# A change to a kernel

A Trainium2 kernel in Tile. Each change is traced through the code before it is run; then its result is given, and at the end why.

## The inputs

From the reference program:

~~~python
D_MODEL = 1024
BATCH = 1
SEQ = 1024
DEPTH = 1
MEM_LEN = 256
RET_HEADS = 8
RET_DK = 64
RET_DV = 64
RET_CHUNK = 128
RET_WIDTH = RET_HEADS * RET_DV
RET_THETA_BASE = 10000.0
DIFF_HEADS = 4
DIFF_DQK = 64
DIFF_DV = 2 * DIFF_DQK
DIFF_WIDTH = DIFF_HEADS * DIFF_DV
Q_BLOCK = 128
MIX_WIDTH = RET_WIDTH + DIFF_WIDTH
RET_QK_COLS = RET_HEADS * RET_DK
DIFF_QK_COLS = DIFF_HEADS * 2 * DIFF_DQK
IN_SIZES = (RET_QK_COLS, RET_QK_COLS, RET_WIDTH, RET_WIDTH, DIFF_QK_COLS, DIFF_QK_COLS, DIFF_WIDTH)
IN_COLS = 2 * RET_QK_COLS + 2 * RET_WIDTH + 2 * DIFF_QK_COLS + DIFF_WIDTH
XATTN_HEADS = 4
XATTN_DH = D_MODEL // XATTN_HEADS
FFN_HIDDEN = -(-(8 * D_MODEL) // (3 * 256)) * 256
EPS = 1e-6
kernel_name = "hymba_retention_diffattn_memxattn_swiglu"
_drawn_inputs = setup_inputs
def setup_inputs(seed: int = 0) -> dict:
    key = jax.random.key(seed)
    ks = jax.random.split(key, 24)
    f32 = jnp.float32
    def w(k, shape, fan_in):
        return jax.random.normal(k, shape, f32) * (fan_in ** -0.5)
    def gain(k, shape):
        return 1.0 + 0.02 * jax.random.normal(k, shape, f32)
    L = DEPTH
    return {
        "x": jax.random.normal(ks[0], (BATCH, SEQ, D_MODEL), f32),
        "mem": jax.random.normal(ks[1], (BATCH, MEM_LEN, D_MODEL), f32),
        "norm_mix": gain(ks[2], (L, D_MODEL)),
        "w_in": w(ks[3], (L, D_MODEL, IN_COLS), D_MODEL),
        "diff_q_gain": gain(ks[4], (L, DIFF_DQK)),
        "diff_k_gain": gain(ks[5], (L, DIFF_DQK)),
        "diff_lambda": 0.1 * jax.random.normal(ks[6], (L, 4, DIFF_DQK), f32),
        "diff_subln": gain(ks[7], (L, DIFF_DV)),
        "group_scale": gain(ks[8], (L, MIX_WIDTH)),
        "w_out": w(ks[9], (L, MIX_WIDTH, D_MODEL), MIX_WIDTH),
        "norm_x": gain(ks[10], (L, D_MODEL)),
        "norm_mem": gain(ks[11], (L, D_MODEL)),
        "xq": w(ks[12], (L, D_MODEL, D_MODEL), D_MODEL),
        "xkv": w(ks[13], (L, D_MODEL, 2 * D_MODEL), D_MODEL),
        "xq_gain": gain(ks[14], (L, XATTN_DH)),
        "xk_gain": gain(ks[15], (L, XATTN_DH)),
        "xo": w(ks[16], (L, D_MODEL, D_MODEL), D_MODEL),
        "norm_ffn": gain(ks[17], (L, D_MODEL)),
        "w_gate": w(ks[18], (L, D_MODEL, FFN_HIDDEN), D_MODEL),
        "w_up": w(ks[19], (L, D_MODEL, FFN_HIDDEN), D_MODEL),
        "w_down": w(ks[20], (L, FFN_HIDDEN, D_MODEL), FFN_HIDDEN),
    }
def setup_inputs(seed=0):
    import zlib
    import numpy as np
    out = dict(_drawn_inputs(seed))
    spreads = {}
    factors = {'diff_q_gain': 6.183,
     'diff_k_gain': 5.316,
     'diff_subln': 5.216,
     'group_scale': 4.805,
     'norm_x': 8.0,
     'norm_mem': 8.0,
     'xq_gain': 8.0,
     'xk_gain': 8.0,
     'norm_ffn': 13.698}
    for name, (base, spread) in spreads.items():
        noise = np.random.default_rng([zlib.crc32(name.encode()), seed]).standard_normal(out[name].shape)
        drawn = base * np.exp(spread * noise) if base else spread * noise
        out[name] = __import__('jax').numpy.asarray(drawn.astype(out[name].dtype))
    for name, factor in factors.items():
        out[name] = (out[name] * factor).astype(out[name].dtype)
    return out
~~~

## The kernel

This version passes the check below. Parts that the changes do not touch are left out, as marked.

~~~python
from contextlib import ExitStack, nullcontext
import numpy as np
import concourse.bacc as bacc
import concourse.bass as bass
import concourse.tile as tile
from concourse import bass_utils, mybir
F32 = mybir.dt.float32
F32R = mybir.dt.float32r
I32 = mybir.dt.int32
AF = mybir.ActivationFunctionType
ALU = mybir.AluOpType
AX = mybir.AxisListType
P = 128
S = 1024
D = 1024
NT = 8
KB = 8
M = 256
HID = 2816
NH = HID // P
EPS = 1e-6
MAGIC = 0x5F3759DF
NP = NH // 2
G_MIX, G_MEM, G_GS, G_SUB, G_DQ, G_DK, G_XQ, G_XK = 0, 8, 16, 24, 25, 26, 27, 29
NG = 31
U_RET, U_DIF, U_OUT, U_KV, U_XQ, U_XO, U_GU, U_DN = 0, 16, 28, 36, 52, 60, 68, 112
NU = 134
NW, NST, NT4, NH1, NH5, LEAD = 9, 3, 6, 12, 8, 4
AT_R = (0, 2, 3, 5)
AT_D = (0, 2, 3)
def body(ctx, tc, a, out):
    nc = tc.nc
    pin = [False]
    class Engine:
        def __init__(self, eng):
            self.eng = eng
        def __getattr__(self, name):
            f = getattr(self.eng, name)
            def call(*args, **kw):
                r = f(*args, **kw)
                return tc.keep_in_program_order(r) if pin[0] else r
            return call
    ve, sc, gp, sp = (Engine(e) for e in (nc.vector, nc.scalar, nc.gpsimd, nc.sync))
    class pe:
        @staticmethod
        def matmul(*args, **kw):
            return tc.keep_in_program_order(nc.tensor.matmul(*args, **kw))
        @staticmethod
        def transpose(*args, **kw):
            return tc.keep_in_program_order(nc.tensor.transpose(*args, **kw))
    cp = ctx.enter_context(tc.tile_pool(name="const", bufs=1))
    big = ctx.enter_context(tc.tile_pool(name="big", bufs=2))
    stp = ctx.enter_context(tc.tile_pool(name="stp", bufs=NST))
    up = ctx.enter_context(tc.tile_pool(name="up", bufs=NW))
    kvp = ctx.enter_context(tc.tile_pool(name="kvp", bufs=2))
    tp4 = ctx.enter_context(tc.tile_pool(name="tp4", bufs=NT4))
    sm = ctx.enter_context(tc.tile_pool(name="sm", bufs=2))
    drp = ctx.enter_context(tc.tile_pool(name="drp", bufs=1, space=bass.MemoryType.DRAM))
    ps_mm = ctx.enter_context(tc.tile_pool(name="ps_mm", bufs=2, space=bass.MemoryType.PSUM))
    ps_s = ctx.enter_context(tc.tile_pool(name="ps_s", bufs=2, space=bass.MemoryType.PSUM))
    ps_ms = ctx.enter_context(tc.tile_pool(name="ps_ms", bufs=2, space=bass.MemoryType.PSUM))
    def t4(name, dt=F32):
        return tp4.tile([P, 1024], dt, tag="t4", name=name)
    def kv8(name, dt=F32):
        return kvp.tile([P, 2, 1024], dt, tag="kv", name=name)
    def mm(name):
        return ps_mm.tile([P, 512], F32, tag="mm", name=name)
    def ms(name):
        return ps_ms.tile([P, 512], F32, tag="ms", name=name)
    def s2(name):
        return ps_s.tile([P, 1024], F32, tag="S", name=name)
    def small(n, tag, name):
        return sm.tile([P, n], F32, tag=tag, name=name)
    def bc(ap, n):
        return ap.unsqueeze(2).broadcast_to([ap.shape[0], ap.shape[1], n])
    def low(eng, dst, src, hi):
        if eng is gp and len(dst.shape) == 2:
            for c in cut4(dst.shape[1]):
                eng.tensor_tensor(out=dst[:, c], in0=src[:, c], in1=hi[:, c].bitcast(F32), op=ALU.subtract)
            return
        eng.tensor_tensor(out=dst, in0=src, in1=hi.bitcast(F32), op=ALU.subtract)
    def cut4(n):
        return [slice(c, min(n, c + 256)) for c in range(0, n, 256)]
    def raw(name):
        return stp.tile([P, 1024], F32, tag="st", name=name)
    ntp_ = [None]
    def unit(i, name, eng=None, pool=None, heng=None, stage=raw, pin=False):
        st = stage(f"st_{name}")
        sp.dma_start(st, a["w"][i])
        if pool is ntp_[0] and pool is not None:
            t = pool.tile([P, 2, 1024], F32R, tag="nt", name=f"u_{name}")
            hi, lo = t[:, 0], t[:, 1]
        else:
            hi, lo = ((pool or up).tile([P, 1024], F32R, tag="w", name=f"u{x}_{name}") for x in "hl")
        if heng is None:
            c = sc.copy(hi, st)
            if pin:
                tc.keep_in_program_order(c)
        else:
            heng.tensor_copy(hi, st)
        low(eng or gp, lo, st, hi)
        return hi, lo
    def mm3(ps, pairs, start=True, stop=True, **kw):
        n = len(pairs)
        for i, ((lh, ll), (rh, rl)) in enumerate(pairs):
            pe.matmul(ps, lh, rh, start=start and i == 0, stop=False, **kw)
            pe.matmul(ps, lh, rl, start=False, stop=False, **kw)
            pe.matmul(ps, ll, rh, start=False, stop=stop and i == n - 1, **kw)
    def mmf(ps, pairs):
        n = len(pairs)
        for i, (l, r) in enumerate(pairs):
            pe.matmul(ps, l, r, start=i == 0, stop=i == n - 1)
    def rsqrt(ss, n, mean, name, src=None):
        src = ss if src is None else src
        xh = small(32, "rs_x", f"rx_{name}")[:, :n]
        y = small(32, "rs_y", f"ry_{name}")[:, :n]
        w = small(32, "rs_w", f"rw_{name}")[:, :n]
        ve.tensor_scalar(out=xh, in0=src, scalar1=-0.5 * mean, scalar2=-0.5 * EPS, op0=ALU.mult, op1=ALU.add)
        ve.tensor_scalar(out=ss, in0=src, scalar1=mean, scalar2=EPS, op0=ALU.mult, op1=ALU.add)
        ve.tensor_scalar(out=y.bitcast(I32), in0=ss.bitcast(I32), scalar1=1, scalar2=None,
                         op0=ALU.logical_shift_right)
        ve.tensor_scalar(out=y.bitcast(I32), in0=y.bitcast(I32), scalar1=-1, scalar2=MAGIC,
                         op0=ALU.mult, op1=ALU.add)
        for it in range(3):
            if n == 1:
                ve.scalar_tensor_tensor(out=w, in0=y, scalar=xh, in1=y, op0=ALU.mult, op1=ALU.mult)
            else:
                ve.tensor_tensor(out=w, in0=y, in1=y, op=ALU.mult)
                ve.tensor_tensor(out=w, in0=w, in1=xh, op=ALU.mult)
            dst = ss if it == 2 else y
            ve.scalar_tensor_tensor(out=dst, in0=w, scalar=1.5, in1=y, op0=ALU.add, op1=ALU.mult)
    def halves(name):
        return [big.tile([P, KB, 2, 512], F32R, tag="A", name=f"{name}{h}") for h in range(2)]
    def tok(hv, k, t):
        ap = hv[t // 4]
        o = (t % 4) * P
        return ap[:, k, 0, o:o + P], ap[:, k, 1, o:o + P]
    p1 = ExitStack()
    c1 = p1.enter_context(tc.tile_pool(name="c1", bufs=1))
    h1p = p1.enter_context(tc.tile_pool(name="h1p", bufs=NH1))
    h5p = p1.enter_context(tc.tile_pool(name="h5p", bufs=NH5))
    uqp = p1.enter_context(tc.tile_pool(name="uqp", bufs=4))
    t4p = p1.enter_context(tc.tile_pool(name="t4p", bufs=3))
    def h1(name, dt=F32):
        return h1p.tile([P, 256], dt, tag="h1", name=name)
    def t4b(name):
        return t4p.tile([P, 1024], F32, tag="t4b", name=name)
    def h5(name):
        return h5p.tile([P, P], F32, tag="h5", name=name)
    def const(pool, name, shape, eng=sc):
        t = pool.tile(list(shape), F32, tag=name, name=name)
        eng.dma_start(t, a[name])
        return t
    gains = const(cp, "gains", (P, NG))
    lam_t = c1.tile([P, 384], F32, tag="lam", name="lam_t")
# ... lines 156 to 159 left out
    def load_part(kind, g, i):
        if kind == "r":
            return unit(U_RET + 4 * g + i, f"r{g}_{i}", eng=gp, pool=up if i else uqp, pin=True)
        return unit(U_DIF + 3 * g + i, f"d{g}_{i}", pool=uqp if i == 0 else up, pin=True)
    xst, xnt = {}, {}
    def load_xT(q, j, stage):
        st = stage(f"xs{q}_{j}")
        xst[q, j] = st.rearrange("p (k t) -> p k t", k=4)
        sp.dma_start(xst[q, j], a["xT"][:, 4 * j:4 * j + 4, 256 * q:256 * q + 256])
        if q > 1:
            g = bc(gains[:, G_MIX + 4 * j:G_MIX + 4 * j + 4], 256)
            for i in range(4):
                tc.keep_in_program_order(gp.tensor_tensor(out=xst[q, j][:, i:i + 1], in0=xst[q, j][:, i:i + 1],
                                                          in1=g[:, i:i + 1], op=ALU.mult))
    def load_x(t, stage):
        xnt[t] = stage(f"x_{t}")
        sp.dma_start(xnt[t], a["x"][t])
    def split_x(q, j):
        s3 = xst.pop((q, j))
        hv, o = xT[q // 2], 256 * (q % 2)
# ... lines 180 to 190 left out
    rstd = cp.tile([P, NT], F32, tag="rstd", name="rstd")
    rstd2 = cp.tile([P, NT], F32, tag="rstd2", name="rstd2")
    def token_norm(q):
        for t in (2 * q, 2 * q + 1):
            xt = xnt.pop(t)
            sc.activation(xt, xt, AF.Square, accum_out=rstd[:, t:t + 1])
        sl = rstd[:, 2 * q:2 * q + 2]
        with tc.high_priority():
            rsqrt(sl, 2, 1.0 / D, f"x{q}")
        ve.tensor_tensor(out=rstd2[:, 2 * q:2 * q + 2], in0=sl, in1=sl, op=ALU.mult)
# ... lines 201 to 205 left out
    ones = const(cp, "ones", (P, 3))
# ... lines 207 to 222 left out
    gx = cp.tile([P, 11], F32, tag="gx", name="gx")
    ve.tensor_scalar(out=gx[:, 0:4], in0=gains[:, G_GS:G_GS + 4], scalar1=0.5, scalar2=None, op0=ALU.mult)
    ve.tensor_scalar(out=gx[:, 4:8], in0=gains[:, G_GS + 4:G_GS + 8], scalar1=gains[:, G_SUB:G_SUB + 1],
                     scalar2=0.8, op0=ALU.mult, op1=ALU.mult)
    ve.tensor_scalar(out=gx[:, 8:9], in0=gains[:, G_DK:G_DK + 1], scalar1=0.125, scalar2=None, op0=ALU.mult)
    ve.tensor_scalar(out=gx[:, 9:11], in0=gains[:, G_XK:G_XK + 2], scalar1=1.0 / 16, scalar2=None, op0=ALU.mult)
    ve.tensor_tensor(out=gx[:, 9:11], in0=gx[:, 9:11], in1=gains[:, G_XQ:G_XQ + 2], op=ALU.mult)
    Rs = []
    for i in range(2):
        r = c1.tile([P, P], F32, tag=f"R{i}", name=f"R{i}")
        gp.memset(r, 0.0)
        Rs.append(r)
    mix_d = drp.tile([KB, P, S], F32, tag="mix", name="mix_d")
# ... lines 236 to 254 left out
    pend2, pend3 = [], []
    def cols(u, k, n, o=0, w=None):
        kk = 1024 // n
        b = n * (k % kk) + o
        w = n if w is None else w
        hi, lo = u[k // kk]
        return hi[:, b:b + w], lo[:, b:b + w]
    class Ret:
        def __init__(self, g, w):
            self.g, self.w = g, w
            self.msk = c1.tile([P, 2, P], F32, tag="msk", bufs=2, name=f"msk{g}")
            sp.dma_start(self.msk, a["msk"][:, g])
            self.xi = c1.tile([P, P], F32, tag="xi", bufs=2, name=f"xi{g}")
            sp.dma_start(self.xi, a["xi"][:, g])
            self.o, self.rg = t4b(f"ro{g}"), t4b(f"rg{g}")
            self.st = {}
        def gemm(self, t, i):
            if i == 0:
                self.ps = mm(f"g_r{self.g}_{t}")
            g, ps = self.g, self.ps
            mm3(ps, [(tok(xT, k, t), cols(self.w, k, 512)) for k in (2 * i, 2 * i + 1)], start=i == 0, stop=i == 3)
            if i < 3:
                return
            A, B, qk, v = (h1(f"r{x}{g}_{t}") for x in "ABqv")
            v = v[:, 0:P]
            self.st[t] = qk, v
            r32 = lambda ap: ap.rearrange("p (a b) -> p a b", b=32)
            src = r32(ps[:, 0:256])
            cosb = tab[:, t, 0:1, :].broadcast_to([P, 8, 32])
            sinb = tab[:, t, 1:2, :].broadcast_to([P, 8, 32])
            A, B, dst = r32(A), r32(B), r32(qk)
            ve.tensor_tensor(out=A, in0=src, in1=cosb, op=ALU.mult)
            ve.tensor_tensor(out=B, in0=src, in1=sinb, op=ALU.mult)
            gp.tensor_tensor(out=dst[:, 0::2, :], in0=A[:, 0::2, :], in1=B[:, 1::2, :], op=ALU.subtract)
            gp.tensor_tensor(out=dst[:, 1::2, :], in0=A[:, 1::2, :], in1=B[:, 0::2, :], op=ALU.add)
            sc.activation(v, ps[:, 256:384], AF.Copy, scale=rstd[:, t:t + 1])
            sc.activation(self.rg[:, t * P:t * P + P], ps[:, 384:512], AF.Copy, scale=rstd[:, t:t + 1])
        def e1(self, n):
            pass
# ... lines 294 to 310 left out
        def m2(self, n):
            nm = f"{self.g}_{n}"
            qk, v = self.st[n]
            self.sk = sk = s2(f"rsk{nm}")
            for h in range(2):
                q = slice(64 * h, 64 * h + 64)
                pe.matmul(sk[:, 512 * h:512 * h + P], self.kT[q, :], self.qT[q, :], start=True, stop=True)
            if n < NT - 1:
                pe.matmul(sk[:, 128:256], self.kz, v, start=True, stop=True)
            self.scm = h1(f"rsc{nm}").rearrange("p (h c) -> p h c", h=2)
            ve.tensor_tensor(out=self.scm, in0=sk.rearrange("p (h c) -> p h c", h=2)[:, :, 0:P], in1=self.msk,
                             op=ALU.mult)
# ... lines 323 to 351 left out
            def f0(last):
                sqs.append(t4(f"rsq{g}"))
                sc.activation(sqs[0], o, AF.Square)
                ve.tensor_reduce(out=ss, in_=p64(sqs[0]), axis=AX.X, op=ALU.add)
            def f1(last):
                sc.activation(sqs[0], rg, AF.Tanh, scale=0.5)
                rsqrt(ss, 16, 1.0 / 64, f"r{g}")
            def f2(last):
                ve.scalar_tensor_tensor(out=rg, in0=sqs[0], scalar=1.0, in1=rg, op0=ALU.add, op1=ALU.mult)
                for c in cut4(1024):
                    gp.tensor_tensor(out=rg[:, c], in0=rg[:, c], in1=o[:, c], op=ALU.mult)
            def f3(last):
                ve.tensor_tensor(out=p64(o), in0=p64(rg), in1=bc(ss, 64), op=ALU.mult)
            fins.extend([f0, f1, f2, f3] + to_mix(o, g, gx[:, g:g + 1]))
    class Diff:
        def __init__(self, g, w):
            self.g, self.w = g, w
            self.kT = kv8(f"dkT{g}", F32R)
            self.kv = kvp.tile([P, NT, 2 * P], F32, tag="kv", name=f"dkv{g}")
            self.o = t4b(f"do{g}")
            self.q, self.ks, self.ss = {}, {}, {}
# ... lines 373 to 390 left out
        def kvgemm(self, t, k0, k1):
            if k0 == 0:
                self.ps = mm(f"kv{self.g}_{t}")
            mm3(self.ps[:, 0:256], [(tok(xT, k, t), cols(self.w[1:], k, 256)) for k in range(k0, k1)],
                start=k0 == 0, stop=k1 == KB)
        def gemm(self, t, i):
            if t % 2 == 0:
                if i < 2:
                    self.qgemm(t // 2, i)
                    return
                k0, k1 = 4 * (i - 2), 4 * (i - 1)
            else:
                k0, k1 = 2 * i, 2 * i + 2
            self.kvgemm(t, k0, k1)
            if i == 3:
                sc.copy(self.kv[:, t, :], self.ps[:, 0:256])
                self.ks[t] = self.kv[:, t, 0:P]
        def e1(self, t):
# ... lines 409 to 414 left out
            ss = sm.tile([P, 4], F32, tag="dss", bufs=6, name=f"dsm{nm}")
# ... lines 416 to 427 left out
        def e3(self, t):
            tp = ms(f"dkt{self.g}_{t}")
            pe.transpose(tp[:, 0:P], self.ks.pop(t), ident)
            dst = slice(P * t, P * t + P)
            gk = gx[:, 8:9]
            sc.activation(self.kT[:, 0, dst], tp[:, 0:P], AF.Copy, scale=gk)
            ve.scalar_tensor_tensor(out=self.kT[:, 1, dst], in0=tp[:, 0:P], scalar=gk,
                                    in1=self.kT[:, 0, dst].bitcast(F32), op0=ALU.mult, op1=ALU.subtract)
        def m1(self, i):
# ... lines 437 to 442 left out
            nmx, Z, rz, cf = (sm.tile([P, 2], F32, tag=x, bufs=3, name=f"{x}{nm}") for x in ("nmx", "Z", "rz", "cf"))
# ... lines 444 to 469 left out
            late2.append(lambda: self.m2(i, p0))
            late3.append(lambda: self.m3(i, rz))
        def m2(self, i, p0):
            nm = f"{self.g}_{i}"
            self.aT = t4(f"aT{nm}")
            for b in range(0, i + 1, 4):
                tp = ms(f"pt{nm}_{b}")
                nb = min(4, i + 1 - b)
                for j in range(nb):
                    pe.transpose(tp[:, j * P:j * P + P], p0[:, (b + j) * P:(b + j + 1) * P], ident)
                dst = self.aT[:, b * P:(b + nb) * P]
                if (b // 4 + i) % 2:
# ... lines 482 to 484 left out
        def m3(self, i, rz):
            av = ms(f"av{self.g}_{i}")
            mmf(av[:, :P], [(self.aT[:, j * P:j * P + P], self.kv[:, j, P:2 * P]) for j in range(i + 1)])
            sc.activation(self.o[:, i * P:i * P + P], av[:, :P], AF.Copy, scale=rz[:, 0:1])
            if i == NT - 1:
                self.finish()
        def finish(self):
            g, o = self.g, self.o
            ss = small(16, "ss16", f"doss{g}")[:, :8]
            def f0(last):
                sq = t4(f"dosq{g}")
                sc.activation(sq, o, AF.Square)
                ve.tensor_reduce(out=ss, in_=sq.rearrange("p (a d) -> p a d", d=P), axis=AX.X, op=ALU.add)
            def f1(last):
                rsqrt(ss, 8, 1.0 / P, f"do{g}")
            def f2(last):
                o3 = o.rearrange("p (a d) -> p a d", d=P)
                ve.tensor_tensor(out=o3, in0=o3, in1=bc(ss, P), op=ALU.mult)
            fins.extend([f0, f1, f2] + to_mix(o, 4 + g, gx[:, 4 + g:5 + g]))
    class Mem:
        def __init__(self):
            self.h, self.l = ([t4(f"memT{x}{i}", F32R) for i in range(2)] for x in "hl")
            for j in range(2):
                st = raw(f"memTs{j}")
                sp.dma_start(st, a["memT"][:, 4 * j:4 * j + 4, :].rearrange("p k t -> p (k t)"))
                for i in range(4):
                    k = 4 * j + i
                    gm = gains[:, G_MEM + k:G_MEM + k + 1]
                    sl = slice(256 * i, 256 * i + 256)
                    sc.activation(self.h[j][:, sl], st[:, sl], AF.Copy, scale=gm)
                    ve.scalar_tensor_tensor(out=self.l[j][:, sl], in0=st[:, sl], scalar=gm,
                                            in1=self.h[j][:, sl].bitcast(F32), op0=ALU.mult, op1=ALU.subtract)
            self.rm = cp.tile([P, 2], F32, tag="rm", name="rm")
            for t in range(2):
                mt = t4(f"mem{t}")
                sp.dma_start(mt, a["mem"][t])
                sc.activation(mt, mt, AF.Square, accum_out=self.rm[:, t:t + 1])
            rsqrt(self.rm, 2, 1.0 / D, "m")
            self.kn = kv8("kn")
            self.vx = kv8("vx")
            self.ssk = small(8, "ssk", "ssk")
            self.u = {}
        def load(self, c):
            if c < 8:
                self.u[c] = [unit(U_KV + 2 * c + i, f"kv{c}_{i}", eng=ve, pool=up if i else uqp, pin=c < 1) for i in range(2)]
        def gemm(self, c, i):
            t, h = divmod(i, 2)
            if i == 0:
                self.load(c + 2)
                load_mix(c)
            if h == 0:
                self.ps = mm(f"xkv_{c}_{t}")
            ps = self.ps
            b = lambda k: slice(256 * (k % 4) + t * P, 256 * (k % 4) + t * P + P)
            mm3(ps[:, 0:256], [((self.h[k // 4][:, b(k)], self.l[k // 4][:, b(k)]), cols(self.u[c], k, 256))
                               for k in range(4 * h, 4 * h + 4)], start=h == 0, stop=h == 1)
            if h == 0:
                return
            dst = (self.kn if c < 4 else self.vx)[:, t, 256 * (c % 4):256 * (c % 4) + 256]
            sc.activation(dst, ps[:, 0:256], AF.Copy, scale=self.rm[:, t:t + 1])
            if c < 4:
                sq = h1(f"ksq{c}_{t}")
                sc.activation(sq, dst, AF.Square, accum_out=self.ssk[:, 4 * t + c:4 * t + c + 1])
            if t == 0:
                return
            split_mix()
            if c == 3:
                rsqrt(self.ssk, 8, 1.0 / 256, "kx")
                for j in range(2):
                    k3 = self.kn[:, j].rearrange("p (h d) -> p h d", d=256)
                    ve.tensor_tensor(out=k3, in0=k3, in1=bc(self.ssk[:, 4 * j:4 * j + 4], 256), op=ALU.mult)
    fins, late2, late3 = [], [], []
    objs, ws = {}, {0: w0}
    mem = None
    def item(n):
        if n >= 64:
            return mem, n - 64
        gi = n // NT
        if gi not in objs:
            kind, g = order[gi]
            objs[gi] = (Ret if kind == "r" else Diff)(g, ws[gi])
        return objs[gi], n % NT
    def call(name, n):
        if 0 <= n < 64:
            o, t = item(n)
            getattr(o, name)(t)
    def gemm(n, parts=range(4)):
        for i in parts:
            o, t = item(n)
            if i == 0 and NT <= n < 56:
                gi = n // NT + 1
                kind = order[gi][0]
                at = AT_R if kind == "r" else AT_D
                if t in at:
                    j = at.index(t)
                    ws.setdefault(gi, []).append(load_part(*order[gi], j))
            o.gemm(t, i)
    kord = [g + (4 if kind == "d" else 0) for kind, g in order]
    mixs = []
    def load_mix(i):
        if i < len(kord) - 1:
            kb = kord[i]
            st = t4(f"mixs{kb}")
            sp.dma_start(st, mix_d[kb])
            mixs.append((kb, st))
    def split_mix():
        if mixs:
            kb, st = mixs.pop(0)
            for h in range(2):
                sl = slice(512 * h, 512 * h + 512)
                sc.copy(mixT[h][:, kb, 0, :], st[:, sl])
                low(ve, mixT[h][:, kb, 1, :], st[:, sl], mixT[h][:, kb, 0, :])
    def run_fin(last=False):
        if fins:
            fins.pop(0)(last)
    def drain(lst):
        todo = list(lst)
        lst.clear()
        for f in todo:
            f()
# ... lines 605 to 620 left out
    neglam = cp.tile([P, 1], F32, tag="neglam", name="neglam")
    tc.keep_in_program_order(ve.tensor_tensor(out=lp, in0=lamv[:, 0::2, :], in1=lamv[:, 1::2, :], op=ALU.mult))
    ve.tensor_reduce(out=lsum, in_=lp, axis=AX.X, op=ALU.add)
    sc.activation(lsum, lsum, AF.Exp)
    ve.tensor_tensor(out=neglam, in0=lsum[:, 1:2], in1=lsum[:, 0:1], op=ALU.subtract)
    ve.tensor_scalar(out=neglam, in0=neglam, scalar1=-0.2, scalar2=None, op0=ALU.add)
# ... lines 627 to 667 left out
    kn, vx = mem.kn, mem.vx
    p1.close()
    p2 = ExitStack()
    bp = p2.enter_context(tc.tile_pool(name="bp", bufs=1))
    xr2 = [bp.tile([P, 2, D], F32, tag="B", bufs=4, name=f"xr{t}") for t in range(4)]
    xr = [xr2[t // 2][:, t % 2] for t in range(NT)]
    xnp = p2.enter_context(tc.tile_pool(name="xnp", bufs=2))
    hfp = p2.enter_context(tc.tile_pool(name="hfp", bufs=2))
    ntp = ntp_[0] = p2.enter_context(tc.tile_pool(name="ntp", bufs=2))
    def xnp_tile(name):
        return xnp.tile([P, 1024], F32, tag="xn", name=name)
    def normed(t, grow, name, pool=None):
        r = small(1, "rn", f"r_{name}")
        xn = (pool or xnp_tile)(f"xn_{name}")
        sc.activation(xn, xr[t], AF.Square, accum_out=r)
        rsqrt(r, 1, 1.0 / D, name)
        ve.scalar_tensor_tensor(out=xn, in0=xr[t], scalar=r, in1=grow, op0=ALU.mult, op1=ALU.mult)
        return xn
    def to_hT(t, xn, pool=None):
        n = KB if pool is None else KB // 2
        hv, o = hT[t // 4], (t % 4) * P
        for k0 in range(0, KB, n):
            pt = (pool or s2)(f"tr_x{t}_{k0}")
            for k in range(n):
                pe.transpose(pt[:, k * P:k * P + P], xn[:, (k0 + k) * P:(k0 + k + 1) * P], ident)
            p3 = pt.rearrange("p (k t) -> p k t", t=P)
            ks = slice(k0, k0 + n)
            sc.copy(hv[:, ks, 0, o:o + P], p3)
            low(ve, hv[:, ks, 1, o:o + P], p3, hv[:, ks, 0, o:o + P])
    def gain_row(name):
        g = t4(name)
        sp.dma_start(g, a[name])
        return g
    grow = gain_row("g_x")
    negI = cp.tile([P, P], F32R, tag="negI", name="negI")
    sc.activation(negI, ident, AF.Copy, scale=-1.0)
    hT = [None, None]
    mend = []
    def put(dst, name, t):
        if t % 4 == 0:
            dst[t // 4] = big.tile([P, KB, 2, 512], F32R, tag="A", name=f"{name}{t // 4}")
# ... lines 709 to 725 left out
    def b_sums(p):
        ev, od = xns
        xns.clear()
        eng = gp if p < 2 else ve
        T1, T2, T4 = (hfp.tile([P, 512], F32, tag=f"bs{i}", bufs=1, name=f"bs{p}_{i}") for i in (1, 2, 4))
        T3 = od[:, 0:512]
        for dst, l, r in ((T1, od[:, 0:512], ev[:, 0:512]), (T2, od[:, 512:1024], T1), (T4, ev[:, 512:1024], T2),
                          (T3, od[:, 512:1024], od[:, 0:512])):
            for c in cut4(512) if eng is gp else (slice(0, 512),):
                eng.tensor_tensor(out=dst[:, c], in0=l[:, c], in1=r[:, c], op=ALU.subtract)
        bsrc[p] = {1: ev[:, 0:512], 2: ev[:, 512:1024], 3: od[:, 512:1024], 5: T1, 6: T2, 7: T3, 4: T4}
    def b_tiles(f):
        if f in (1, 2, 3, 7):
            if "B" not in bt:
                bt["B"] = [big.tile([P, 4, 4, 512], F32R, tag="A", name=f"B{x}") for x in "lh"]
            return [t[:, (1, 2, 3, 7).index(f)] for t in bt["B"]]
        if f not in bt:
            pool, tag, n = {5: (kvp, "kv", None), 6: (ntp, "nt", None), 4: (bp, "B", 4)}[f]
            bt[f] = [pool.tile([P, 4, 512], F32R, tag=tag, bufs=n, name=f"B{f}{x}") for x in "lh"]
        return bt[f]
    def b_part(p, f, pool, eng=None):
        pt = pool(f"bt{p}_{f}")
        for k in range(4):
            pe.matmul(pt[:, k * P:k * P + P], bsrc[p][f][:, k * P:k * P + P], ident, is_transpose=True,
                      start=k == 0, stop=True, skip_group_check=True)
        p3 = pt.rearrange("p (k t) -> p k t", t=P)
        lo, hi = (x[:, :, P * p:P * p + P] for x in b_tiles(f))
        sc.copy(hi, p3)
        b_flush()
        if p < 2 or f in (2, 5, 7, 4):
            low(ve, lo, p3, hi)
            return
        def rest():
            pe.matmul(p3, negI, hi, start=False, stop=True, skip_group_check=True)
            sc.copy(lo, p3)
        bpend.append(rest)
    bpend = []
    def b_flush():
        while bpend:
            bpend.pop(0)()
    res_d = [drp.tile([P, D], F32, tag=f"res{t}", name=f"res_d{t}") for t in range(NT)]
    hd = {}
    def head(h):
        uq = [unit(U_XQ + 2 * h + i, f"xq{h}_{i}") for i in range(2)]
        uo = [unit(U_XO + 2 * h + i, f"xo{h}_{i}") for i in range(2)]
        vh = tp4.tile([P, 2, 2, 256], F32R, tag="t4", name=f"xv{h}")
        vsl = vx[:, :, 256 * h:256 * h + 256]
        sc.copy(vh[:, :, 0, :], vsl)
        low(gp, vh[:, :, 1, :], vsl, vh[:, :, 0, :])
        hd[h] = [uq, uo, vh, None]
    def head_k(h):
        kT = tp4.tile([P, 2, 2, 256], F32R, tag="t4", name=f"xkT{h}")
        tp = ms(f"xkt{h}")
        for i in range(2):
            for t in range(2):
                pe.transpose(tp[:, i * 256 + t * P:i * 256 + t * P + P],
                             kn[:, t, 256 * h + i * P:256 * h + i * P + P], ident)
        for i in range(2):
            gk = gx[:, 9 + i:10 + i]
            sc.activation(kT[:, i, 0, :], tp[:, i * 256:i * 256 + 256], AF.Copy, scale=gk)
            ve.scalar_tensor_tensor(out=kT[:, i, 1, :], in0=tp[:, i * 256:i * 256 + 256], scalar=gk,
                                    in1=kT[:, i, 0, :].bitcast(F32), op0=ALU.mult, op1=ALU.subtract)
        hd[h][3] = kT
    def two(ap):
        return ap.rearrange("p (i t) -> p i t", i=2)
    def part2(name, src):
        t = tp4.tile([P, 2, 2, 256], F32R, tag="t4", name=name)
        sc.copy(t[:, :, 0, :], src)
        low(ve, t[:, :, 1, :], src, t[:, :, 0, :])
        return t
    st = {}
    def xG(n):
        h, p = divmod(n, 4)
        if p == 0:
            head(h)
        uq = hd[h][0]
        hv, o = hT[p // 2], 256 * (p % 2)
        ps = s2(f"xq{n}")[:, 0:512]
        for i in range(2):
            mm3(ps[:, 256 * i:256 * i + 256],
                [(cols(uq, k, 256, i * P, P), (hv[:, k, 0, o:o + 256], hv[:, k, 1, o:o + 256])) for k in range(KB)])
        sq = hfp.tile([P, 512], F32, tag="xsq", bufs=1, name=f"xsq{n}")
        qT = part2(f"xqT{n}", two(ps))
        sc.activation(sq, ps, AF.Square)
        st[n] = [qT, sq]
    def xR(n):
        qT, sq = st[n]
        sp_ = ms(f"xss{n}")
        for e in range(2):
            for i in range(2):
                pe.matmul(sp_[:, e:e + 1], sq[:, 256 * i + e * P:256 * i + e * P + P], ones[:, 2:3],
                          start=i == 0, stop=i == 1)
        rq = small(2, "rq", f"rq{n}")
        rsqrt(rq, 2, 1.0 / 256, f"q{n}", src=sp_[:, 0:2])
        st[n] = [qT, rq]
    def xS(n):
        h, p = divmod(n, 4)
        qT, rq = st[n]
        kT = hd[h][3]
        s = s2(f"xs{n}")
        for e in range(2):
            mm3(s[:, 256 * e:256 * e + 256],
                [((qT[:, i, 0, e * P:e * P + P], qT[:, i, 1, e * P:e * P + P]), (kT[:, i, 0, :], kT[:, i, 1, :]))
                 for i in range(2)])
        nmx = small(2, "xnm", f"xm{n}")
        Z = sm.tile([P, 2], F32, tag="xZ", bufs=3, name=f"xZ{n}")
        ve.tensor_reduce(out=nmx, in_=two(s[:, 0:512]), axis=AX.X, op=ALU.max, negate=True)
        ve.tensor_tensor(out=nmx, in0=nmx, in1=rq, op=ALU.mult)
        pr = hfp.tile([P, 512], F32, tag="xp", bufs=1, name=f"xp{n}")
        for e in range(2):
            sc.activation(pr[:, 256 * e:256 * e + 256], s[:, 256 * e:256 * e + 256], AF.Exp,
                          bias=nmx[:, e:e + 1], scale=rq[:, e:e + 1], accum_out=Z[:, e:e + 1])
        ve.reciprocal(Z, Z)
        st[n] = [pr, Z]
    def xT_(n):
        pr, Z = st[n]
        tp = ms(f"xpt{n}")
        for mt in range(2):
            for e in range(2):
                pe.transpose(tp[:, 256 * mt + e * P:256 * mt + e * P + P],
                             pr[:, 256 * e + mt * P:256 * e + mt * P + P], ident)
        st[n] = [part2(f"xpT{n}", two(tp)), Z]
    def xO(n):
        (pT, Z), vh = st[n], hd[n // 4][2]
        ot = ms(f"xot{n}")
        for i in range(2):
            mm3(ot[:, 256 * i:256 * i + 256],
                [((vh[:, mt, 0, i * P:i * P + P], vh[:, mt, 1, i * P:i * P + P]), (pT[:, mt, 0, :], pT[:, mt, 1, :]))
                 for mt in range(2)])
        st[n] = [part2(f"xoT{n}", two(ot)), Z]
    def xX(n, parts=range(4), mm=mm):
        h, p = divmod(n, 4)
        (oT, Z), uo = st[n], hd[h][1]
        for e, c in [divmod(i, 2) for i in parts]:
            t = 2 * p + e
            ps = mm(f"xo{n}_{e}_{c}")
            mm3(ps, [((oT[:, i, 0, e * P:e * P + P], oT[:, i, 1, e * P:e * P + P]),
                      cols(uo[i:i + 1], 0, 1024, 512 * c, 512)) for i in range(2)])
            sl = xr[t][:, 512 * c:512 * c + 512]
            with tc.high_priority() if n > 13 else nullcontext():
                ve.scalar_tensor_tensor(out=sl, in0=ps, scalar=Z[:, e:e + 1], in1=sl, op0=ALU.mult, op1=ALU.add)
            if h == 3 and c == 1:
                sp.dma_start(res_d[t], xr[t])
                if e == 0:
                    hd["r"] = small(2, "rn2", f"rf{p}")
                xn = xnp_tile(f"xn_f{t}")
                xns.append(xn)
                with tc.high_priority() if n > 13 else nullcontext():
                    r = hd["r"]
                    sc.activation(xn, xr[t], AF.Square, accum_out=r[:, e:e + 1])
                    if p == 3:
                        rsqrt(r[:, e:e + 1], 1, 1.0 / D, f"f{p}_{e}")
                    elif e:
                        rsqrt(r, 2, 1.0 / D, f"f{p}")
                    for i in ((e,) if p == 3 else range(2) if e else ()):
                        ve.scalar_tensor_tensor(out=xns[i], in0=xr[2 * p + i], scalar=r[:, i:i + 1], in1=hd["g"],
                                                op0=ALU.mult, op1=ALU.mult)
                    if e:
                        b_sums(p)
    xG(0)
    mend.pop(0)(mm)
    mend.pop(0)(mm)
    head_k(0)
    mend.pop(0)(mm)
    xR(0)
    for n in range(15):
        old = list(mend)
        mend.clear()
        xS(n)
        xG(n + 1)
        if n == 11:
            hd["g"] = gain_row("g_ffn")
        xT_(n)
        if n == 0:
            old[0](mm)
        else:
            for i in range(4):
                if i == 3:
                    xR(n + 1)
                xX(n - 1, (i,))
                if n == 14:
                    b_part(0, (1, 2, 3)[i] if i < 3 else 7, ms)
        if n % 4 == 3:
            head_k(n // 4 + 1)
        xO(n)
        if n == 0:
            xR(n + 1)
    xS(15)
    b_part(0, 5, ms)
    xX(14, (0, 1))
    b_part(0, 6, ms)
    with tc.high_priority():
        xT_(15)
    xX(14, (2, 3))
    b_part(0, 4, ms)
    with tc.high_priority():
        xO(15)
    b_part(1, 1, ms)
    b_part(1, 2, ms)
    xX(15, (0, 1))
    b_flush()
    xX(15, (2, 3))
    def add(eng, dst, x, y):
        eng.tensor_tensor(out=dst, in0=x, in1=y, op=ALU.add)
    def sub(eng, dst, x, y):
        eng.tensor_tensor(out=dst, in0=x, in1=y, op=ALU.subtract)
    class Forms:
        def __init__(self, j):
            self.j, self.fs, self.s = j, {}, {}
            if j:
                gu = bp.tile([P, 2, 1024], F32, tag="B", bufs=4, name=f"gu{j}")
                self.g, self.u = gu[:, 0], gu[:, 1]
                sp.dma_start(gu, a["w"][U_GU + 2 * j:U_GU + 2 * j + 2].rearrange("i p c -> p i c"))
            else:
                self.g, self.u = (raw(f"gu{j}_{i}") for i in range(2))
                for i, t in enumerate((self.g, self.u)):
                    sp.dma_start(t, a["w"][U_GU + 2 * j + i])
        def form(self, f, eng=None, between=None):
            g, u, s = self.g, self.u, self.s
            A11, A12, A21, A22 = g[:, 0:512], g[:, 512:1024], u[:, 0:512], u[:, 512:1024]
            eng = eng or ve
            if f in (5, 3):
                s["a" if f == 5 else "b"] = (t4 if f == 5 or self.j == 0 else xnp_tile)(f"s{f}_{self.j}")
            if f == 5:
                src = s["a"][:, 0:512]
                add(ve, src, A21, A22)
            elif f == 6:
                src = s["a"][:, 512:1024]
                sub(ve, src, s["a"][:, 0:512], A11)
            elif f == 3:
                src = s["b"][:, 0:512]
                sub(ve, src, A12, s["a"][:, 512:1024])
            elif f == 7:
                src = s["b"][:, 512:1024]
                sub(ve, src, A11, A21)
            else:
                src = {1: A11, 2: A12, 4: A22}[f]
            self.fs[f] = t = up.tile([P, 2, 512], F32R, tag="w", name=f"f{f}_{self.j}")
            sc.copy(t[:, 0], src)
            if between:
                between()
            low(eng, t[:, 1], src, t[:, 0])
    wd, wT = {}, {}
    def w_load(p):
        wd[p] = [raw(f"wd{p}_{i}") for i in range(2)]
        for i in range(2):
            sp.dma_start(wd[p][i], a["w"][U_DN + 2 * p + i])
    def w_forms(p):
        r = wd.pop(p)
        B11, B12, B21, B22 = r[0][:, 0:512], r[0][:, 512:1024], r[1][:, 0:512], r[1][:, 512:1024]
        sub(ve, B11, B12, B11)
        sub(ve, B12, B22, B12)
        sub(ve, B22, B22, B11)
        sub(ve, B21, B21, B22)
        wT[p] = drp.tile([2, P, 1024], F32, tag=f"wT{p}", name=f"wT_d{p}")
        for i in range(2):
            sp.dma_start(wT[p][i], r[i])
    gF, Gs = {}, {}
    def g_forms(p):
# ... lines 985 to 987 left out
        d = drp.tile([4, P, 1024], F32, tag=f"gF{p}", name=f"gF_d{p}")
# ... lines 989 to 997 left out
    class GU:
        def __init__(self, j, forms):
            self.j, self.forms, self.fs = j, forms, forms.fs
            self.x = (ms(f"x{j}") if j else s2(f"x{j}"))[:, 0:512]
            self.z, self.y = s2(f"z{j}")[:, 0:512], mm(f"y{j}")
            self.G = self.U = None
        def prod(self, f, c=slice(0, 512)):
            ps = (self.y if f == 2 else self.z if f in (3, 5) else self.x)[:, c]
            A, (bl, bh) = self.fs[f], b_tiles(f)
            mm3(ps, [((A[:, 0, P * kk:P * kk + P], A[:, 1, P * kk:P * kk + P]), (bh[:, kk, c], bl[:, kk, c]))
                     for kk in range(4)], start=f in (1, 2, 5), skip_group_check=f not in (1, 2, 5))
        def after(self, f, c=slice(0, 512)):
            X, Z = self.x[:, c], self.z[:, c]
            if f == 2 and self.G is None:
                self.G = t4(f"G{self.j}")
            if f == 5 and self.U is None:
                self.U = hfp.tile([P, 512], F32, tag="xsq" if self.j % 2 else "xp", bufs=1, name=f"U{self.j}")
# ... lines 1015 to 1023 left out
            if f == 7:
                U = self.U[:, c]
# ... lines 1026 to 1030 left out
        def go(self, f, c=slice(0, 512)):
            self.prod(f, c)
            if f not in (1, 6):
                self.after(f, c)
# ... lines 1035 to 1039 left out
    def d_load(f, p, stage):
        ds[f, p] = s_ = stage(f"ds{f}_{p}")
        d, x = gsrc[f]
        sp.dma_start(s_[:, 0:512], gF[p][d][:, h5_(x)])
        if f in wsrc:
            d, x = wsrc[f]
            sp.dma_start(s_[:, 512:1024], wT[p][d][:, h5_(x)])
        else:
            sp.dma_start(s_[:, 512:1024], a["w"][U_DN + 2 * p + (f > 1)][:, h5_(f == 3)])
    def d_cast(f, p):
        s_ = ds.pop((f, p))
        hi, lo = du[f, p] = [up.tile([P, 1024], F32R, tag="w", name=f"d{x}{f}_{p}") for x in "hl"]
        sc.copy(hi, s_)
        low(ve, lo, s_, hi)
    def d_prod(f, p, i):
        hi, lo = du[f, p]
        sl = slice(P * i, P * i + P)
        ps = Y[i] if f in (2, 5, 3) else xs_[i // 2][:, 512 * (i % 2):512 * (i % 2) + 512]
        mm3(ps, [((hi[:, sl], lo[:, sl]), (hi[:, 512:1024], lo[:, 512:1024]))],
            start=p == 0 and f in (1, 2, 5), stop=p == NP - 1, skip_group_check=f not in (1, 2, 5))
    def early(p):
        for i in range(2):
            d_prod(1, p, i)
# ... lines 1063 to 1067 left out
    def b_parts(p, *fs):
        for f in fs:
            nb[0] += 1
            b_part(p, f, (ms, ms, mm)[nb[0] % 3])
    nb = [0]
    for f, eng in ((5, gp), (6, ve), (3, gp), (7, ve), (4, gp)):
# ... lines 1074 to 1098 left out
    pin[0] = True
    for j in range(NH):
        n, fm, c = None, None, c1 if j == 0 else call_
        if j >= NH - 2:
            gu = bp.tile([P, 2, 1024], F32, tag="B", bufs=4, name=f"ds1_{j}")
# ... lines 1104 to 1154 left out
    pin[0] = False
    xs_.append(s2("dx1"))
    Y = [(mm, ms)[i // 2](f"dy{i}") for i in range(4)]
    X = [xs_[i // 2][:, 512 * (i % 2):512 * (i % 2) + 512] for i in range(4)]
# ... lines 1159 to 1162 left out
    def d_out(f, i):
        for b_, e, c, *last in outs[f]:
            t = 2 * i + e
            dst = res[t][:, h5_(c)]
            add(ve, dst, b_[i], dst)
            if last:
                sp.dma_start(out[t][:, h5_(c)], dst)
    for f in d_order:
        for p in range(NP):
            if f == d_order[0] and p == 5:
                res2 = [bp.tile([P, 2, D], F32, tag="B", bufs=4, name=f"res{t}") for t in range(4)]
                res = [res2[t // 2][:, t % 2] for t in range(NT)]
            if f in need and p in (5, 6, 7, 8):
                e, c = need[f]
                t = 2 * (p - 5) + e
                tc.keep_in_program_order(sp.dma_start(res[t][:, h5_(c)], res_d[t][:, h5_(c)]))
            if (f, p) not in du:
                d_load(f, p, raw if p % 2 else t4)
                d_cast(f, p)
            if f != d_order[-1] or p < NP - 2:
                for i in range(2 if f == 1 and p < 2 else 0, 4):
                    d_prod(f, p, i)
        if f == d_order[-1]:
# ... lines 1186 to 1193 left out
def consts():
# ... lines 1195 to 1207 left out
    causal = np.where(i[None, :] <= i[:, None], 0.0, -1e30)
    ones = np.stack([i < 64, i >= 64, i >= 0], axis=1)
    r = {"tab": tab, "xi": xi, "zeta": zeta, "msk": msk, "ident": np.eye(P), "causal": causal, "ones": ones}
    return {k: np.ascontiguousarray(v, dtype=f) for k, v in r.items()}
def layout(x, mem, norm_mix, w_in, diff_q_gain, diff_k_gain, diff_lambda, diff_subln, group_scale, w_out,
           norm_x, norm_mem, xq, xkv, xq_gain, xk_gain, xo, norm_ffn, w_gate, w_up, w_down):
    r = consts()
    x = x[0]
    mem = mem[0]
    r["x"] = x.reshape(NT, P, D)
    r["xT"] = x.T.reshape(KB, P, S).transpose(1, 0, 2)
    r["mem"] = mem.reshape(2, P, D)
    r["memT"] = mem.T.reshape(KB, P, M).transpose(1, 0, 2)
    w = w_in[0]
    cut = lambda o, c, i: w[:, o + c * i:o + c * i + c]
    def units(m):
        n = m.shape[1]
        kk = 1024 // n
        return m.reshape(KB // kk, kk, P, n).transpose(0, 2, 1, 3).reshape(KB // kk, P, 1024)
    u = []
    for g in range(4):
        u.append(units(np.concatenate([cut(512 * s, 128, g) for s in range(4)], axis=1)))
    for g in range(4):
        u.append(units(cut(2048, 128, g)))
        u.append(units(np.concatenate([cut(2560, 128, g), cut(3072, 128, g)], axis=1)))
    for c in range(2):
        u.append(units(w_out[0][:, 512 * c:512 * c + 512]))
    for c in range(8):
        u.append(units(xkv[0][:, 256 * c:256 * c + 256]))
    for c in range(4):
        u.append(units(xq[0][:, 256 * c:256 * c + 256]))
    u.append(xo[0].reshape(KB, P, D))
    for j in range(NH):
        for m in (w_gate[0], w_up[0]):
            u.append(units(m[:, j * P:j * P + P]))
    u.append(w_down[0].reshape(NH, P, D))
    r["w"] = np.concatenate(u)
    assert r["w"].shape == (NU, P, 1024)
    col = lambda v: v.reshape(-1, P).T
    dup = lambda v: np.concatenate([v, v])[:, None]
    r["gains"] = np.concatenate([col(norm_mix[0]), col(norm_mem[0]), col(group_scale[0]), col(diff_subln[0]),
# ... lines 1249 to 1253 left out
def build(arrays):
    nc = bacc.Bacc("TRN2", target_bir_lowering=False, num_devices=1, dynamic_dma_scratch_size=1024)
    aps = {k: nc.dram_tensor(f"in_{k}_dram", v.shape, mybir.dt.from_np(v.dtype), kind="ExternalInput").ap()
           for k, v in arrays.items()}
    out = nc.dram_tensor("out_0_dram", (NT, P, D), F32, kind="ExternalOutput").ap()
    with tile.TileContext(nc) as tc:
        with ExitStack() as ctx:
            body(ctx, tc, aps, out)
    return nc
def kernel(**inputs):
    arrays = layout(**{k: np.asarray(v) for k, v in inputs.items()})
    nc = build(arrays)
    if not nc.is_finalized():
        nc.finalize()
    feed = {f"in_{k}_dram": v for k, v in arrays.items()}
    r = bass_utils.run_bass_kernel_spmd(nc, [feed], core_ids=[0])
    return r.results[0]["out_0_dram"].reshape(1, S, D)
~~~

## The check

Each version is built for the chip and then run in the instruction-level simulator with its race detector on. The run must end, and the outputs must be finite and agree with the reference within bounds. A version can fail by a data race, a semaphore race, a deadlock, NaN or inf, wrong values, a read of memory that it has not written, or a refusal by the build. The simulator fills memory that was never written with NaN and refuses most reads of bytes that still belong to an earlier tile. Tile gives a tile its slot at its first write; tiles of one tag take their slots in the order in which the code first writes them, while other ready work may be reordered; a deadlock over slots is found when the kernel is built.

## Change 1, to the kernel above

~~~diff
--- before.py
+++ after.py
@@ -524,29 +524,30 @@
             self.vx = kv8("vx")
             self.ssk = small(8, "ssk", "ssk")
             self.u = {}
-        def load(self, c):
-            if c < 8:
-                self.u[c] = [unit(U_KV + 2 * c + i, f"kv{c}_{i}", eng=ve, pool=up if i else uqp, pin=c < 1) for i in range(2)]
+        def load(self, x):
+            if x < 8:
+                pool = (uqp, up, up, uqp, up, up, uqp, up)[x]
+                self.u.setdefault(x // 2, []).extend(
+                    unit(U_KV + 2 * x + i, f"kv{x}_{i}", eng=ve, pool=pool, pin=x < 1) for i in range(2))
         def gemm(self, c, i):
-            t, h = divmod(i, 2)
+            cb, t = divmod(c, 2)
             if i == 0:
                 self.load(c + 2)
                 load_mix(c)
-            if h == 0:
-                self.ps = mm(f"xkv_{c}_{t}")
+                self.ps = mm(f"xkv_{cb}_{t}")
             ps = self.ps
             b = lambda k: slice(256 * (k % 4) + t * P, 256 * (k % 4) + t * P + P)
-            mm3(ps[:, 0:256], [((self.h[k // 4][:, b(k)], self.l[k // 4][:, b(k)]), cols(self.u[c], k, 256))
-                               for k in range(4 * h, 4 * h + 4)], start=h == 0, stop=h == 1)
-            if h == 0:
+            mm3(ps, [((self.h[k // 4][:, b(k)], self.l[k // 4][:, b(k)]), cols(self.u[cb], k, 512))
+                     for k in (2 * i, 2 * i + 1)], start=i == 0, stop=i == 3)
+            if i < 3:
                 return
-            dst = (self.kn if c < 4 else self.vx)[:, t, 256 * (c % 4):256 * (c % 4) + 256]
-            sc.activation(dst, ps[:, 0:256], AF.Copy, scale=self.rm[:, t:t + 1])
-            if c < 4:
-                sq = h1(f"ksq{c}_{t}")
-                sc.activation(sq, dst, AF.Square, accum_out=self.ssk[:, 4 * t + c:4 * t + c + 1])
-            if t == 0:
-                return
+            dst = (self.kn if cb < 2 else self.vx)[:, t, 512 * (cb % 2):512 * (cb % 2) + 512]
+            sc.activation(dst, ps, AF.Copy, scale=self.rm[:, t:t + 1])
+            if cb < 2:
+                for e in range(2):
+                    sq = h1(f"ksq{c}_{e}")
+                    h = 4 * t + 2 * cb + e
+                    sc.activation(sq, dst[:, 256 * e:256 * e + 256], AF.Square, accum_out=self.ssk[:, h:h + 1])
             split_mix()
             if c == 3:
                 rsqrt(self.ssk, 8, 1.0 / 256, "kx")
@@ -808,6 +809,34 @@
         qT = part2(f"xqT{n}", two(ps))
         sc.activation(sq, ps, AF.Square)
         st[n] = [qT, sq]
+    def xG2(m, i):
+        h, hv = m // 2, hT[m % 2]
+        if i == 0:
+            if m % 2 == 0:
+                head(h)
+            hd["q"] = s2(f"xq2_{m}")
+        ps = hd["q"]
+        mm3(ps[:, 512 * i:512 * i + 512],
+            [(cols(hd[h][0], k, 256, i * P, P), (hv[:, k, 0, :], hv[:, k, 1, :])) for k in range(KB)])
+    def xQ2(m):
+        ps = hd["q"]
+        p3 = two(ps)
+        q = [part2(f"xqT{2 * m + e}", p3[:, :, 256 * e:256 * e + 256]) for e in range(2)]
+        sq, sq1 = (hfp.tile([P, 512], F32, tag=tag, bufs=1, name=f"{tag}_{m}") for tag in ("xsq", "xp"))
+        sc.activation(sq, ps[:, 0:512], AF.Square)
+        sc.activation(sq1, ps[:, 512:1024], AF.Square)
+        ve.tensor_tensor(out=sq, in0=sq, in1=sq1, op=ALU.add)
+        for e in range(2):
+            st[2 * m + e] = [q[e], sq]
+    def xR2(m):
+        sq = st[2 * m][1]
+        sp_ = ms(f"xss2_{m}")
+        for e in range(4):
+            pe.matmul(sp_[:, e:e + 1], sq[:, e * P:e * P + P], ones[:, 2:3], start=True, stop=True)
+        rq = small(4, "rq4", f"rq2_{m}")
+        rsqrt(rq, 4, 1.0 / 256, f"q2{m}", src=sp_[:, 0:4])
+        for e in range(2):
+            st[2 * m + e][1] = rq[:, 2 * e:2 * e + 2]
     def xR(n):
         qT, sq = st[n]
         sp_ = ms(f"xss{n}")
@@ -882,25 +911,36 @@
                                                 op0=ALU.mult, op1=ALU.mult)
                     if e:
                         b_sums(p)
-    xG(0)
+    xG2(0, 0)
+    xG2(0, 1)
+    xQ2(0)
     mend.pop(0)(mm)
     mend.pop(0)(mm)
     head_k(0)
     mend.pop(0)(mm)
-    xR(0)
+    xR2(0)
     for n in range(15):
         old = list(mend)
         mend.clear()
         xS(n)
-        xG(n + 1)
+        if n < 12:
+            xG2(n // 2 + 1, n % 2)
+        elif n > 12:
+            xG(n + 1)
+        else:
+            xX(n - 1, (0, 1))
         if n == 11:
             hd["g"] = gain_row("g_ffn")
         xT_(n)
+        if n % 2 and n < 12:
+            xQ2(n // 2 + 1)
         if n == 0:
             old[0](mm)
         else:
-            for i in range(4):
-                if i == 3:
+            for i in range(2 if n == 12 else 0, 4):
+                if i == 3 and n < 12 and n % 2:
+                    xR2(n // 2 + 1)
+                elif i == 3 and n > 12:
                     xR(n + 1)
                 xX(n - 1, (i,))
                 if n == 14:
@@ -908,8 +948,6 @@
         if n % 4 == 3:
             head_k(n // 4 + 1)
         xO(n)
-        if n == 0:
-            xR(n + 1)
     xS(15)
     b_part(0, 5, ms)
     xX(14, (0, 1))
@@ -1232,8 +1270,8 @@
         u.append(units(np.concatenate([cut(2560, 128, g), cut(3072, 128, g)], axis=1)))
     for c in range(2):
         u.append(units(w_out[0][:, 512 * c:512 * c + 512]))
-    for c in range(8):
-        u.append(units(xkv[0][:, 256 * c:256 * c + 256]))
+    for c in range(4):
+        u.append(units(xkv[0][:, 512 * c:512 * c + 512]))
     for c in range(4):
         u.append(units(xq[0][:, 256 * c:256 * c + 256]))
     u.append(xo[0].reshape(KB, P, D))
~~~

### Trace

1. The diff, hunk by hunk.
 - `Mem.load`: the argument becomes x, 0 to 7. Each call extends `self.u[x // 2]` by two units, both from one pool given by a tuple over `uqp` (4 slots) and `up` (9 slots), tag "w".
 - `Mem.gemm`: 512-wide column blocks, one [P,512] PSUM tile of tag "mm" per item, and `ssk` columns written per 256-wide head.
 - New `xG2`, `xQ2`, `xR2`: query GEMM over 512 tokens, an "S" tile of 1024 fp32 (two banks), hfp tags "xsq" and "xp", and a new sm tag "rq4" of 4 floats.
 - Main loop: `xG2(0, 0)`, `xG2(0, 1)`, `xQ2(0)` replace `xG(0)`. `xG2(n // 2 + 1, n % 2)` replaces `xG(n + 1)` for n below 12. n = 12 runs half of `xX(11)` early.
 - `layout`: xkv is cut in four blocks of 512 columns.

2. Layout against load. `units` on [1024,512] gives kk = 2 and four units per block, so 16 units in all and U_XQ = 52 stays right. x = 0 loads units 0 and 1, x = 1 units 2 and 3, x = 7 units 14 and 15. `cols(self.u[cb], k, 512)` takes `u[k // 2]` at offset 512·(k % 2): k = 0 is unit 0, k = 3 is unit 1 at offset 512, k = 7 is unit 3. The indices agree.

3. K/V GEMM trips. c = 0: cb 0, t 0, i = 0 to 3 cover k = 0 to 7, with start at i = 0 and stop at i = 3. The output is 512 fp32, one bank. c = 3: cb 1, t 1, destination `kn[:, 1, 512:1024]`, ssk columns 6 and 7. Over c = 0 to 3 the columns 0,1,4,5,2,3,6,7 are all written before `rsqrt(self.ssk, 8, ...)`. c = 7 writes `vx[:, 1, 512:1024]`. `split_mix` still runs once per c, as it did at i = 3.

4. Do the weight slots run in a circle? Load 3 (uqp, four tiles) is written in the code at the start of c = 1 and needs load 0's tiles, last read at c = 1, i = 1. Its casts are not pinned and those matmuls do not read them. Load 5 (up) at c = 3 waits likewise for load 2's tiles, freed at c = 3, i = 1. Load 6 takes uqp after c = 3 and load 7 takes up after c = 5, i = 1. These printed waits point at matmuls that do not need the waiting load.

5. Load 0 now takes all four uqp slots with pinned copies, where it took two before. While the last mixing group is live, its part 0 holds two of them. The call site lies in the lines left out (627 to 667), so whether that pinned copy precedes the last group's matmuls is open. No printed pinned Scalar instruction of that phase closes a cycle; this stays a smaller risk.

6. `xG2` arithmetic. m = 0: h 0, `hT[0]`; m = 1: h 0, `hT[1]`; m = 7 would be h 3, `hT[1]`. The loop reaches n = 11, so m = 6, i = 1: h 3, tokens 0 to 511, giving items 12 and 13. `xG(14)` and `xG(15)` follow at n = 13 and 14 with head 3 already loaded by m = 6. Every item 0 to 15 gets a query. Each half i fills one bank of the "S" tile with 512 columns, within the one-bank limit that the Trainium skill's PSUM page states.

7. `xQ2` and `xR2`. `two(ps)` is [P,2,512]; the slice for e gives [P,2,256], fitting `part2`. The two squares are added in SBUF and four ones-matmuls give the sums for four token tiles. `rq[:, 2 * e:2 * e + 2]` goes to items 2m and 2m+1. `xR2` at odd n precedes `xS(n + 1)`, so rq exists in time. "rq4" has two buffers, enough for neighbouring m.

8. Next, who writes the tokens `xG2` reads? It reads `hv[:, k, 0, :]` and `hv[:, k, 1, :]`: all 512 tokens of a half, four tiles. `xG` read `o:o + 256`, two tiles. For m = 0 that means tiles 0 to 3 before the first `mend.pop(0)(mm)`. The old `xG(0)` needed only tiles 0 and 1 there.

9. What do the `mend` entries write? The lines that append them are left out (709 to 725). Printed facts narrow it. Each entry is called with a PSUM pool function, and `to_hT(t, xn, pool=None)` has just such an argument, splitting into blocks of `KB // 2` transposes, 512 columns each, one "mm" tile per block. The printed lines use exactly four entries: three pops and `old[0](mm)`. Tag "A" of `big` has two slots; `mixT` holds two and `hT` takes them over, and `put` makes a new half at `t % 4 == 0`. If `mixT` splits by tokens as `xT` does, `hT[1]` cannot be written until the projection of tiles 4 to 7 has read `mixT[1]`. That fits four deferred transposes, tiles 4 to 7, the fourth being tile 7. Tiles 0 to 3 are then written earlier and step 8's m = 0 read closes.

10. Trip n = 0 by hand. Before the loop three entries run: tiles 4, 5, 6. Then `old = list(mend)` holds one. `xS(0)` runs, then `if n < 12: xG2(n // 2 + 1, n % 2)` is `xG2(1, 0)`, with `hv = hT[1]` and `rhs = hv[:, k, 0, :]`, tiles 4 to 7. Only after that, and after `xT_(0)`, comes `old[0](mm)`. The version before read `hT[1]` first at n = 1 through `xG(2)`, and tiles 6 and 7 at n = 2, both after `old[0]`.

11. Can reordering save it? Tile derives dependencies from the order of accesses in the code. The read stands before the write, so the write of tile 7 is ordered after the read. The matmuls are also kept in program order, and the fourth entry's transposes come after those of `xG2(1, 0)`. The 128 columns of tile 7 in `hT[1]`, hi and lo for all eight k, are read with only the slot's former tenant in them. Could `old[0]` write `hT[0]` instead? The old `xG(1)` read tiles 2 and 3 before `old[0]`, so that half was already complete.

12. Remaining places. At n = 12, `xX(11, (0, 1))` runs early and the later range starts at 2, so each part runs once; `st[11]` comes from `xO(11)`. "xsq" and "xp" have one buffer each: `xp` of item n is read by `xT_(n)` before `xQ2` reuses it, and the summed `sq` is read by `xR2` in the same trip. The "S" tag holds one query tile over two trips while `xS` uses the other slot, and that one is freed by its reductions and Exp.

13. Weighing. The K/V rewrite closes on its indices. The pinned load 0 is possible trouble only. The read of `hT[1]` at n = 0 ahead of the fourth `mend` entry is met on every schedule, provided that entry is the transpose of a tile in 4 to 7, which the signature, the count and the slot order all support. The forecast is a refused read of bytes not yet written by the new tile and still belonging to an earlier one.

Verdict before the run: it reads memory that it has not written, or goes out of bounds (chance of passing: 13 in 100).

### Result

The version deadlocked.

~~~text
DeadlockException: Deadlock detected!
Tile ul_xo3_0_9022 (needed by I-9024, InstTensorTensor from kernel.py::40) is waiting for a slot of tag 'w' of pool 'up' (bufs=9); all of that tag's slots are held by uh_xo2_0_8500, uh_xo2_1_8509, uh_xo3_0_9021, uh_xq3_0_9003, uh_xq3_1_9012, ul_xo2_0_8501, ul_xo2_1_8510, ul_xq3_0_9004, ul_xq3_1_9013.
Tile gu0_1_9977 (needed by I-9979, InstDMACopy from kernel.py::40) is waiting for a slot of tag 'st' of pool 'stp' (bufs=3); all of that tag's slots are held by gu0_0_9976, st_xo3_0_9019, st_xo3_1_9028.
Tile xqT13_9179 (needed by I-9180, InstTensorCopy from kernel.py::40) is waiting for a slot of tag 't4' of pool 'tp4' (bufs=6); all of that tag's slots are held by g_ffn_9166, xoT10_9118, xpT11_9173, xqT12_9176, xv2_8516, xv3_9037.
If the tiles on a line above must be live at the same time, raise bufs= for their tag or give some of them another tag.
  line 1303, in kernel: nc = build(arrays)
  line 1297, in build: with tile.TileContext(nc) as tc:
~~~

## Trying a fix

Third message line: `xqT13` waits for a "t4" slot; six are held. `xQ2(6)` at n = 11 needs seven tiles: xv2, xv3, g_ffn, xoT10, xpT11, xqT12, xqT13. xoT10 leaves after `xX(10, (3,))`, queued behind `xR2(6)`. That needs the Square, which Tile orders behind xqT13's Vector `low` on the same PSUM bank: a circle. The other lines follow: ul_xo3_0 waits for xo2's tiles, held until `xX(11)`; gu0_1 waits behind xo3's staging. Two query tiles per `xQ2`, with head 3 loaded a trip earlier, set it off. A repair must remove one tile; `hd["g"]` is first read in `xX(12)` at n = 13, so g_ffn can wait until n = 12. Step 10's likely early read of `hT[1]` is mended too: `old[0](mm)` goes before `xG2(1, 0)`.

~~~diff
--- before.py
+++ after.py
@@ -924,4 +924,6 @@
         mend.clear()
         xS(n)
+        if n == 0:
+            old[0](mm)
         if n < 12:
             xG2(n // 2 + 1, n % 2)
@@ -930,12 +932,10 @@
         else:
             xX(n - 1, (0, 1))
-        if n == 11:
+        if n == 12:
             hd["g"] = gain_row("g_ffn")
         xT_(n)
         if n % 2 and n < 12:
             xQ2(n // 2 + 1)
-        if n == 0:
-            old[0](mm)
-        else:
+        if n:
             for i in range(2 if n == 12 else 0, 4):
                 if i == 3 and n < 12 and n % 2:
~~~

At n = 11 six "t4" tiles remain, as at n = 3 and 7, so `xqT13` gets the slot that xkT2 leaves after `xS(11)`. At n = 12 g_ffn joins xv3, xkT3, xqT13 and xoT11, and xpT12 makes six; xoT12 takes the slot freed by `xX(11)`. The moved `mend` call uses only the "mm" pool as far as printed. The main risk is what that left-out entry does, or another fault behind this one. Chance of passing: 77 in 100.

The patched version passed the check.

The run confirms that the two hunks together build and pass; the patched version was not run on a chip. The lines that move g_ffn cure the deadlock, giving up that load's earlier start. The lines that move the `mend` call act only at n = 0; they rest on a guess at left-out lines, and no run tested them alone. "with head 3 loaded a trip earlier" is no cause: `xG(12)` already made xv3 live at n = 11. "A repair must remove one tile" is too strict: issuing `xR2` after `xX(10, (3,))` would also break the circle, though that was not run.

## Why change 1 failed

A tile gets its slot at its first write, so a tag must have a slot free without help from work that itself has to wait for the waiting write. The deciding order is Tile's: accesses by two engines to one PSUM bank of a tile keep code order, reads included. The "S" tile's banks are read by both Vector and Scalar, and the tensor queue is pinned by `keep_in_program_order`.

Before the change, `xG(12)` made one query tile, so the same `if n == 11:` load ended at exactly `NT4 = 6`.

On a chip. The build stops while the instructions are being ordered, so no program exists and nothing reaches a chip.

The trace in hindsight. The miss is a place that no step visited: tag "t4". Step 12 checked "xsq", "xp" and "S" but did not count `part2` tiles, although `xQ2` makes two of them at once where `xG` made one. It thereby assumed that six slots still sufficed.

Steps 8 to 11 describe another fault, probable but not certain because the lines that fill `mend` are left out: the read of `hT[1]` at n = 0 before `old[0](mm)`. It was not run, since the build stopped first. The patched version calls that entry before `xG2(1, 0)`, so its pass does not show whether the fault was there. Step 13 ranked that read first without counting the slots that the build must grant before any run.

To carry over. When a change keeps more tiles live at once, as by making two items' tiles together, list the live tiles of each shared tag at the peak trip, including one-off tiles such as a gain row, against `bufs`. Then check whether the next release stands behind work that must wait for the waiting write; a release that is merely later in the code is no circle.
